# A change to a kernel

A Trainium2 kernel in Tile. Each change is traced through the code before it is run; then its result is given, and at the end why.

## The inputs

From the reference program:

~~~python
D_MODEL = 1024
BATCH = 1
SEQ = 512
DEPTH = 1
HEAD_DIM = 64
SB_HEADS = 8
DIL_PAIRS = ((128, 1), (512, 4), (2048, 16))
DIL_HEADS_PER_GROUP = 4
DIL_HEADS = DIL_HEADS_PER_GROUP * len(DIL_PAIRS)
SB_WIDTH = SB_HEADS * HEAD_DIM
DIL_WIDTH = DIL_HEADS * HEAD_DIM
DIL_OUT_WIDTH = DIL_HEADS_PER_GROUP * HEAD_DIM
IN_WIDTH = 3 * SB_WIDTH + 3 * DIL_WIDTH + 2 * D_MODEL
D_FF = ((8 * D_MODEL + 3 * 256 - 1) // (3 * 256)) * 256
Q_BLOCK = 128
RMS_EPS = 1e-6
ALIBI_MAX_BIAS = 8.0
SPLITS = tuple(int(c) for c in np.cumsum([SB_WIDTH, SB_WIDTH, SB_WIDTH, DIL_WIDTH, DIL_WIDTH, DIL_WIDTH, D_MODEL]))
kernel_name = "hybrid_stickbreak_dilated_gated"
_drawn_inputs = setup_inputs
def setup_inputs(seed: int = 0) -> dict:
    key = jax.random.key(seed)
    ks = jax.random.split(key, 11)
    f32 = jnp.float32
    def nrm(k, shape, fan_in):
        return jax.random.normal(k, shape, f32) * (fan_in ** -0.5)
    return {
        "x": jax.random.normal(ks[0], (BATCH, SEQ, D_MODEL), f32),
        "norm_mix_g": 1.0 + 0.01 * jax.random.normal(ks[1], (DEPTH, D_MODEL), f32),
        "w_in": nrm(ks[2], (DEPTH, D_MODEL, IN_WIDTH), D_MODEL),
        "w_sb_up": nrm(ks[3], (DEPTH, SB_WIDTH, D_MODEL), SB_WIDTH),
        "w_dil_up": nrm(ks[4], (DEPTH, DIL_OUT_WIDTH, D_MODEL), DIL_OUT_WIDTH),
        "w_out": nrm(ks[5], (DEPTH, D_MODEL, D_MODEL), D_MODEL),
        "norm_ffn_g": 1.0 + 0.01 * jax.random.normal(ks[6], (DEPTH, D_MODEL), f32),
        "w_ffn_in": nrm(ks[7], (DEPTH, D_MODEL, 2 * D_FF), D_MODEL),
        "w_ffn_out": nrm(ks[8], (DEPTH, D_FF, D_MODEL), D_FF),
        "norm_final_g": 1.0 + 0.01 * jax.random.normal(ks[9], (D_MODEL,), f32),
    }
def setup_inputs(seed=0):
    import zlib
    import numpy as np
    out = dict(_drawn_inputs(seed))
    spreads = {}
    factors = {'norm_mix_g': 8.0, 'norm_ffn_g': 7.821, 'norm_final_g': 5.701}
    for name, (base, spread) in spreads.items():
        noise = np.random.default_rng([zlib.crc32(name.encode()), seed]).standard_normal(out[name].shape)
        drawn = base * np.exp(spread * noise) if base else spread * noise
        out[name] = __import__('jax').numpy.asarray(drawn.astype(out[name].dtype))
    for name, factor in factors.items():
        out[name] = (out[name] * factor).astype(out[name].dtype)
    return out
~~~

## The kernel

This version passes the check below.

~~~python
import math
from contextlib import ExitStack, nullcontext
import concourse.bass as bass
import concourse.bass_isa as bass_isa
import concourse.tile as tile
from concourse import mybir
from concourse._compat import with_exitstack
from concourse.masks import make_identity
F32 = mybir.dt.float32
F32R = mybir.dt.float32r
BF16 = mybir.dt.bfloat16
AF = mybir.ActivationFunctionType
ALU = mybir.AluOpType
P = 128
S = 512
D = 1024
KD = D // P
DFF = 2816
KF = DFF // P
EPS = 1e-6
NEG = -(2.0 ** 100)
NOSYNC = mybir.DependencyInfo(mybir.DependencyClass.NoSync, mybir.DependencyReason.SCHED_ONLY)
BANKS = {"proj": 2, "att": 3}
RAW, NQ, N4, N2, NS = 3, 16, 9, 6, 4
@with_exitstack
def trunk_kernel(ctx, tc, xT, gains, w_in, w_up, w_o, w_f, w_d, bias, out):
    nc = tc.nc
    V, A, G, T = nc.vector, nc.scalar, nc.gpsimd, nc.tensor
    cp = ctx.enter_context(tc.tile_pool(name="cp", bufs=1))
    wp = ctx.enter_context(tc.tile_pool(name="wp", bufs=3))
    xp = ctx.enter_context(tc.tile_pool(name="xp", bufs=1))
    pp = ctx.enter_context(tc.tile_pool(name="pp", bufs=2, space=bass.MemoryType.PSUM))
    def pair(name):
        return pp.tile([P, 2, S], F32, tag="att", name=name, bufs=BANKS["att"])
    def bank(tag, name):
        if tag == "proj":
            return pp.tile([P, S], F32, tag=tag, name=name, bufs=BANKS[tag])
        return pair(name)[:, 0, :]
    warm = cp.tile([P, P], BF16)
    V.memset(warm, 0.0)
    pw = bank("proj", "warm")
    for _ in range(9):
        T.matmul(pw, warm, warm.unsqueeze(1).to_broadcast([P, 4, P]), start=True, stop=True)
    A.preload_act_table_set("natural_log_exp_and_others")
    chunks = []
    def add_chunks(ap, n, per):
        for i in range(n):
            chunks.append((ap[i], per))
    add_chunks(w_in, 46, 1024)
    add_chunks(w_up, 8, 768)
    add_chunks(w_o, 8, 1024)
    add_chunks(w_f, 44, 1024)
    for f in range(KD):
        for o, n in ((0, 1024), (1024, 1024), (2048, 768)):
            chunks.append((w_d[f][:, o:o + n], n))
    raws, parts = {}, {}
    state = {"dma": 0, "split": 0}
    def dma_chunk(i):
        ap, n = chunks[i]
        r = wp.tile([P, 1024], F32, tag="raw", name=f"raw{i}", bufs=RAW)
        nc.sync.dma_start(out=r[:, :n], in_=ap)
        raws[i] = r
    def split_chunk(i):
        n = chunks[i][1]
        r = raws.pop(i)
        hi = wp.tile([P, 1024], F32R, tag="whi", name=f"whi{i}")
        lo = wp.tile([P, 1024], F32R, tag="wlo", name=f"wlo{i}")
        A.copy(hi[:, :n], r[:, :n])
        V.tensor_tensor(out=lo[:, :n], in0=r[:, :n], in1=hi[:, :n].bitcast(F32), op=ALU.subtract)
        parts[i] = (hi, lo)
    def weights(i, ahead=2):
        with tc.high_priority() if i > 4 else nullcontext():
            while state["split"] <= min(i + ahead, len(chunks) - 1):
                j = state["split"]
                while state["dma"] <= min(j + 2, len(chunks) - 1):
                    dma_chunk(state["dma"])
                    state["dma"] += 1
                split_chunk(j)
                state["split"] += 1
        return parts[i]
    def mm3(ps, shi, slo, mhi, mlo, first, last):
        T.matmul(ps, shi, mhi, start=first, stop=False)
        T.matmul(ps, shi, mlo, start=False, stop=False)
        T.matmul(ps, slo, mhi, start=False, stop=last)
    def split_to(hi, lo, src):
        A.copy(hi, src)
        V.tensor_tensor(out=lo, in0=src, in1=hi.bitcast(F32), op=ALU.subtract)
    xh, xl = [], []
    sqp = ctx.enter_context(tc.tile_pool(name="sqp", bufs=2))
    gt = cp.tile([P, 24], F32)
    nc.gpsimd.dma_start(out=gt, in_=gains)
    def norm_split(k, x, gcol, hi, lo):
        g = gt[:, gcol + k:gcol + k + 1]
        i = A.mul(hi, x, g)
        V.scalar_tensor_tensor(out=lo, in0=x, scalar=g, in1=hi.bitcast(F32), op0=ALU.mult, op1=ALU.subtract)
        return i
    def norm_square(k, x, acc, name):
        sq = acc if k == 0 else sqp.tile([P, S], F32, tag="sq", name=f"sq{name}_{k}")
        A.activation(sq, x, AF.Square)
        if k:
            G.tensor_tensor(out=acc, in0=acc, in1=sq, op=ALU.add)
    attp = tc.tile_pool(name="attp", bufs=1)
    ap_ = attp.__enter__()
    def wide(name, dt=F32):
        return ap_.tile([P, 2, S], dt, tag="t4", name=name, bufs=N4)
    def small(name, dt=F32):
        return ap_.tile([P, S], dt, tag="t2", name=name, bufs=N2)
    acc1 = cp.tile([P, S], F32, tag="acc", name="acc1")
    for i in range(2):
        raws[i] = wp.tile([P, 1024], F32, tag="raw", name=f"raw{i}", bufs=RAW)
        parts[i] = tuple(wp.tile([P, 1024], F32R, tag=f"w{t}", name=f"w{t}{i}") for t in ("hi", "lo"))
    state.update(dma=2, split=2)
    xw = []
    for k in range(KD):
        if k % 2 == 0:
            cs = slice(k * P, (k + 2) * P)
            for i in range(2):
                nc.sync.dma_start(out=raws[i][:, cs], in_=w_in[i][:, cs])
                if i == 0:
                    xw.append(wide(f"x{k // 2}"))
                    nc.sync.dma_start(out=xw[-1][:, 0, :], in_=xT[k])
        else:
            nc.sync.dma_start(out=xw[-1][:, 1, :], in_=xT[k])
    for k in range(KD):
        cs = slice(k * P, (k + 2) * P)
        if k % 2 == 0:
            split_to(parts[0][0][:, cs], parts[0][1][:, cs], raws[0][:, cs])
        hi = xp.tile([P, S], F32R, tag=f"xh{k}", name=f"xh{k}")
        lo = xp.tile([P, S], F32R, tag=f"xl{k}", name=f"xl{k}")
        last_split = norm_split(k, xw[k // 2][:, k % 2, :], 0, hi, lo)
        if k % 2 == 0:
            split_to(parts[1][0][:, cs], parts[1][1][:, cs], raws[1][:, cs])
        xh.append(hi)
        xl.append(lo)
    with tc.high_priority():
        for x in xw:
            i = A.activation(x, x, AF.Square)
            tc.add_manual_dep(i.ins, last_split.ins.name, NOSYNC, reason="issue order")
        V.tensor_tensor(out=xw[0], in0=xw[0], in1=xw[1], op=ALU.add)
        V.tensor_tensor(out=xw[2], in0=xw[2], in1=xw[3], op=ALU.add)
        V.tensor_tensor(out=xw[0], in0=xw[0], in1=xw[2], op=ALU.add)
        V.tensor_tensor(out=acc1, in0=xw[0][:, 0, :], in1=xw[0][:, 1, :], op=ALU.add)
    ident = cp.tile([P, P], F32)
    make_identity(nc, ident)
    idb = cp.tile([P, P], BF16)
    V.tensor_copy(idb, ident)
    ones = cp.tile([P, P], F32)
    G.memset(ones, 1.0)
    mh = cp.tile([P, 8], F32)
    G.memset(mh, -0.5)
    tri0 = small("tri0")[:, :P]
    G.memset(tri0, -1.0)
    G.affine_select(out=tri0, in_=tri0, pattern=[[-1, P]], compare_op=ALU.is_ge, fill=0.0, base=0, channel_multiplier=1)
    tri = cp.tile([P, P], F32R)
    V.tensor_copy(tri, tri0)
    mask0 = small("mask0")[:, :2 * P].rearrange("p (a b) -> p a b", a=2)
    G.memset(mask0, NEG)
    G.affine_select(out=mask0, in_=mask0, pattern=[[0, 2], [-1, P]], compare_op=ALU.is_ge, fill=0.0, base=0, channel_multiplier=1)
    mask = cp.tile([P, 2, P], BF16)
    V.tensor_copy(mask, mask0)
    def blk(t, kind, c):
        if kind == 0:
            return t[:, c * P:(c + 1) * P]
        return t.rearrange("p (i c) -> p c i", c=4)[:, c, :]
    def row_factors(acc, sq, n, name):
        ps = bank("att", f"ss{name}")
        for t in (acc, sq):
            for j in range(n if t is not None else 0):
                T.matmul(ps[:, j:j + 1], blk(t, j // 4, j % 4), ones[:, 0:1], start=t is acc and j == 0,
                         stop=t is sq or sq is None, skip_group_check=True)
        ms = cp.tile([P, 8], F32, tag="ms", name=f"ms{name}")
        i = V.tensor_scalar(out=ms[:, :n], in0=ps[:, :n], scalar1=1.0 / D, scalar2=EPS, op0=ALU.mult, op1=ALU.add)
        r = cp.tile([P, 8], F32, tag="r", name=f"r{name}")
        G.tensor_tensor(out=r[:, :n], in0=ms[:, :n], in1=mh[:, :n], op=ALU.pow)
        return r, i
    def broadcast_rows(r, c0, n, name):
        dg = sqp.tile([P, S], F32, tag="sq", name=f"dg{name}")
        for c in range(n):
            d = dg[:, c * P:(c + 1) * P]
            if c % 2:
                A.mul(d, ident, r[:, c:c + 1])
            else:
                V.tensor_scalar_mul(d, ident, r[:, c:c + 1])
        ps = bank("att", f"rb{name}")
        T.matmul(ps[:, :n * P], ones, dg[:, :n * P], start=True, stop=True)
        return ps
    ticks, steps = [0], []
    def start(gen, after=0):
        steps.append([ticks[0] + after, gen])
    def tick(n=1):
        ticks[0] += n
        for s in list(steps):
            if (s[0]() if callable(s[0]) else ticks[0] >= s[0]):
                try:
                    w = next(s[1])
                    s[0] = w if callable(w) else ticks[0] + w
                except StopIteration:
                    steps.remove(s)
    rows = {}
    def row_steps():
        with tc.high_priority():
            rows["r1"], _ = row_factors(acc1, None, 8, "1")
        yield 7
        with tc.high_priority():
            rbp = broadcast_rows(rows["r1"], 0, 4, "1")
            rows["rb"] = cp.tile([P, S], F32, tag="rb", name="rb1")
            V.tensor_copy(rows["rb"], rbp)
    ci = [0]
    def next_weights(ahead=2):
        w = weights(ci[0], ahead)
        ci[0] += 1
        return w
    def product(ps, mh_, ml_, w, nk, first=True, last=True, k0=0):
        hi, lo = w
        for k in range(nk):
            cs = slice(k * P, (k + 1) * P)
            mm3(ps, hi[:, cs], lo[:, cs], mh_[k0 + k], ml_[k0 + k], first and k == 0, last and k == nk - 1)
            tick()
    def proj_feature(name, scale=None, ps=None, blocks=False):
        if ps is None:
            ps = bank("proj", f"pj{name}")
            product(ps, xh, xl, next_weights(), KD)
        rb = rows["rb"]
        o = ap_.tile([P, S], F32, tag="qk", name=name, bufs=NQ)
        view = (lambda t, out=False: t.rearrange("p (c i) -> p i c" if out else "p (i c) -> p i c", c=4)) if blocks else (lambda t, out=False: t)
        with tc.high_priority():
            if scale is None:
                V.tensor_tensor(out=view(o, True), in0=view(ps), in1=view(rb), op=ALU.mult)
            else:
                V.scalar_tensor_tensor(out=view(o, True), in0=view(ps), scalar=scale, in1=view(rb), op0=ALU.mult, op1=ALU.mult)
        return o
    def proj_token(name, kind, wide_, pairs=0):
        v = ap_.tile([P, 4, wide_], F32, tag=name, name=name)
        nk = 1024 // wide_
        if wide_ == 512:
            banks = []
            for i in range(pairs):
                p = pair(f"pv{name}{i}")
                banks += [p[:, 0, :], p[:, 1, :]]
            banks += [bank("proj", f"pv{name}{c}") for c in range(len(banks), 4)]
            order = [(j, c) for j in range(KD // nk) for c in range(4)]
            w = {}
        else:
            w = {0: next_weights(), 1: next_weights(1)}
            order = [(j, c) for c in range(4) for j in range(KD // nk)]
            banks = {}
        for j, c in order:
            if j not in w:
                w[j] = next_weights()
            if c not in banks if wide_ != 512 else False:
                banks[c] = bank("proj", f"pv{name}{c}")
            ps = banks[c][:, :wide_]
            whi, wlo = w[j]
            for i in range(nk):
                k = j * nk + i
                cs = slice(i * wide_, (i + 1) * wide_)
                mm3(ps, blk(xh[k], kind, c), blk(xl[k], kind, c), whi[:, cs], wlo[:, cs], k == 0, k == KD - 1)
                tick()
            if j == KD // nk - 1:
                with tc.high_priority():
                    A.mul(v[:, c, :], ps, rows["r1"][:, 4 * kind + c:4 * kind + c + 1])
        return v
    o_hi, o_lo = {}, {}
    def split_out(i, name, src):
        if i < 4:
            hi = ap_.tile([P, S], F32R, tag=f"oh{name}", name=f"oh{name}")
            lo = ap_.tile([P, S], F32R, tag=f"ol{name}", name=f"ol{name}")
        else:
            hi, lo = (ap_.tile([P, S], F32R, tag="st", name=f"o{t}{name}", bufs=NS) for t in "hl")
        split_to(hi, lo, src)
        o_hi[i], o_lo[i] = hi, lo
    hs = [slice(0, 64), slice(64, 128)]
    def sb_pair(n, q, k, v, hb, done):
        def scores(name, parts):
            ps = pair(f"z{n}{name}")
            for i, (a, o) in enumerate(parts):
                for h in range(2):
                    T.matmul(ps[:, h, o:o + S - a * P], k[hs[h], a * P:(a + 1) * P], q[hs[h], a * P:], start=i == 0, stop=False, skip_group_check=True)
            for h in range(2):
                diag = ps[:, h, :].rearrange("p (a b) -> p a b", b=P)
                diag = diag[:, 0:4:3, :] if len(parts) == 2 else diag[:, 0:1, :]
                T.matmul(diag, idb, mask[:, :len(parts)], start=False, stop=False, skip_group_check=True)
            return ps
        def breaks(name, ps, w):
            new = wide if w == S else lambda nm, dt=F32: small(nm, dt).rearrange("p (h q) -> p h q", h=2)
            ps = ps[:, :, :w]
            t, hi, lo = new(f"t{n}{name}"), new(f"h{n}{name}", F32R), new(f"l{n}{name}", F32R)
            A.activation(t, ps, AF.Abs)
            A.activation(t, t, AF.Exp, scale=-1.0)
            A.activation(t, t, AF.Ln, bias=1.0)
            V.scalar_tensor_tensor(out=t, in0=ps, scalar=0.0, in1=t, op0=ALU.max, op1=ALU.add)
            split_to(hi, lo, t)
            return ps, t, hi, lo, lambda: new(f"e{n}{name}")
        def weigh(ps, t, hi, lo, new):
            for m in (hi, lo):
                for h in range(2):
                    T.matmul(ps[:, h, :], tri, m[:, h, :], start=False, stop=m is lo, skip_group_check=True)
            e = new()
            A.activation(e, ps, AF.Exp)
            return e
        def side(o, lhs, rhs, first):
            for h in range(2):
                T.matmul(o[hs[h]], lhs(h), rhs[:, h, :], start=first, stop=False, skip_group_check=True)
        bx = breaks("x", scores("x", [(1, 0), (3, 384)]), S)
        yield 2
        by = breaks("y", scores("y", [(2, 0)]), 256)
        yield 2
        bz = breaks("z", scores("z", [(0, 0)]), S)
        yield 10
        ex = weigh(*bx)
        yield 3
        ey = weigh(*by)
        yield 4
        ez = weigh(*bz)
        val = lambda a: lambda h: v()[:, a, (hb + h) * 64:(hb + h + 1) * 64]
        one = lambda h: ones[:, :64]
        yield lambda: v() is not None
        pb = pair(f"b{n}")
        side(pb[:, 1, 0:384], one, bx[1][:, :, 0:384], True)
        side(pb[:, 1, 384:512], one, bx[1][:, :, 384:512], False)
        side(pb[:, 0, 256:512], one, by[1], True)
        f = wide(f"f{n}").rearrange("p a b -> p (a b)")[:, 256:1024]
        A.activation(f, pb.rearrange("p a b -> p (a b)")[:, 256:1024], AF.Exp, scale=-1.0)
        side(pb[:, 0, 0:256], val(2), ey, False)
        done.append(n)
        yield 3
        pa = pair(f"a{n}")
        side(pa[:, 1, 0:384], val(1), ex[:, :, 0:384], True)
        side(pa[:, 1, 384:512], val(3), ex[:, :, 384:512], False)
        side(pa[:, 0, :], val(0), ez, True)
        o = small(f"o{n}")
        A.copy(o[:, :P], pa[:, 0, :P])
        V.tensor_tensor(out=o[:, P:], in0=pa[:, 0, P:], in1=f[:, 256:640], op=ALU.mult)
        V.tensor_tensor(out=o[:, P:], in0=pa[:, 1, 0:384], in1=o[:, P:], op=ALU.add)
        V.tensor_tensor(out=o[:, 256:], in0=o[:, 256:], in1=f[:, 0:256], op=ALU.mult)
        V.tensor_tensor(out=o[:, 256:], in0=pb[:, 0, 0:256], in1=o[:, 256:], op=ALU.add)
        V.tensor_tensor(out=o[:, 384:], in0=o[:, 384:], in1=f[:, 640:768], op=ALU.mult)
        V.tensor_tensor(out=o[:, 384:], in0=pa[:, 1, 384:512], in1=o[:, 384:], op=ALU.add)
        split_out(n, f"s{n}", o)
    def by_token(t):
        return t.rearrange("p h (c i) -> p h i c", c=4)
    def by_block(t):
        return t.rearrange("p h (i c) -> p h i c", c=4)
    def dil_pair(n, q, k, v):
        cb = [slice(c * P, (c + 1) * P) for c in range(4)]
        tl = [None] * 4
        for g in (1, 2, 0, 3):
            ps = pair(f"d{n}{g}")
            gq, c0 = g % 3, g // 3
            for c in range(c0, 4):
                for h in range(2):
                    T.matmul(ps[:, h, cb[c]], k[gq][hs[h], cb[c - c0]], q[gq][hs[h], cb[c]], start=True, stop=True)
            tl[g] = wide(f"p{n}{g}")
            vt = lambda y: y[:, :, c0 * P:].rearrange("p h (c i) -> p h c i", i=P)
            V.tensor_tensor(out=vt(tl[g]), in0=vt(ps), in1=bt[:, 2 * n:2 * n + 2, g, :].unsqueeze(2).to_broadcast([P, 2, 4 - c0, P]), op=ALU.add)
            yield 4
        t0, t1, t2, t3 = tl
        m, mb = wide(f"m{n}"), wide(f"mb{n}")
        V.tensor_tensor(out=mb, in0=t1, in1=t2, op=ALU.max)
        V.tensor_tensor(out=by_block(m), in0=by_block(t0), in1=by_token(mb), op=ALU.max)
        V.tensor_tensor(out=m[:, :, P:], in0=m[:, :, P:], in1=t3[:, :, P:], op=ALU.max)
        flat = lambda y: y.rearrange("p h s -> p (h s)")
        G.partition_all_reduce(flat(mb), flat(m), P, bass_isa.ReduceOp.max)
        for g in (1, 2, 0, 3):
            t = tl[g]
            if g in (1, 2):
                V.tensor_tensor(out=by_token(t), in0=by_token(t), in1=by_block(mb), op=ALU.subtract)
                A.activation(t, t, AF.Exp)
            else:
                s = slice(P * (g // 3), S)
                V.tensor_tensor(out=t[:, :, s], in0=t[:, :, s], in1=mb[:, :, s], op=ALU.subtract)
                A.activation(t[:, :, s], t[:, :, s], AF.Exp)
        V.tensor_tensor(out=m, in0=t1, in1=t2, op=ALU.add)
        V.tensor_tensor(out=by_block(mb), in0=by_block(t0), in1=by_token(m), op=ALU.add)
        V.tensor_tensor(out=mb[:, :, P:], in0=mb[:, :, P:], in1=t3[:, :, P:], op=ALU.add)
        yield 36
        yield lambda: v() is not None
        pn = pair(f"n{n}")
        for g in (1, 2, 0, 3):
            o = pn[:, int(g in (1, 2)), :]
            for c in range(g // 3, 4):
                for h in range(2):
                    cl = (2 * n + h) * 64
                    T.matmul(o[hs[h], cb[c]], v()[g % 3][:, c - g // 3, cl:cl + 64], tl[g][hs_all, h, cb[c]],
                             start=g < 2 and c == 0, stop=g > 1 and c == 3, skip_group_check=True)
        pl = bank("att", f"dl{n}")
        for h in range(2):
            T.matmul(pl[hs[h]], ones[:, :64], mb[:, h, :], start=True, stop=True)
        rl, nb = small(f"rl{n}"), small(f"nb{n}")
        A.copy(nb, pn[:, 1, :])
        V.reciprocal(rl, pl)
        nt = small(f"nt{n}")
        one = lambda t: t.unsqueeze(1)
        V.tensor_tensor(out=by_block(one(nt)), in0=by_block(one(pn[:, 0, :])), in1=by_token(one(nb)), op=ALU.add)
        V.tensor_tensor(out=rl, in0=nt, in1=rl, op=ALU.mult)
        split_out(4 + n, f"d{n}", rl)
    hs_all = slice(0, P)
    vals = {}
    done = []
    bt = None
    def sb_all():
        for n in range(4):
            yield lambda: f"k{n}" in vals
            yield 4
            yield from sb_pair(n, vals[f"q{n}"], vals[f"k{n}"], lambda: vals.get("vs"), 2 * n, done)
    def dil_all():
        nonlocal bt
        yield lambda: len(done) == 4
        bt = ap_.tile([P, 4, 512], F32, tag="vs", name="bt").rearrange("p a (b c) -> p a b c", b=4)
        nc.gpsimd.dma_start(out=bt.rearrange("p a b c -> p (a b c)"), in_=bias)
        yield 12
        for n in range(2):
            yield lambda: f"dk{n}2" in vals
            yield 4
            yield from dil_pair(n, [vals[f"dq{n}{g}"] for g in range(3)], [vals[f"dk{n}{g}"] for g in range(3)], lambda: vals.get("vd"))
    def project(n):
        vals[f"q{n}"] = proj_feature(f"sq{n}", 0.125)
        vals[f"k{n}"] = proj_feature(f"sk{n}")
    def project_dil(n):
        for g in range(3):
            vals[f"dq{n}{g}"] = proj_feature(f"dq{g}{n}", 0.125, blocks=g > 0)
            vals[f"dk{n}{g}"] = proj_feature(f"dk{g}{n}", blocks=g > 0)
    first = [bank("proj", f"first{i}") for i in range(2)]
    w = [next_weights(1 - i) for i in range(2)]
    for j in range(KD):
        for i in range(2):
            cs = slice(j * P, (j + 1) * P)
            mm3(first[i], w[i][0][:, cs], w[i][1][:, cs], xh[j], xl[j], j == 0, j == KD - 1)
    def first_steps():
        yield from row_steps()
        vals["q0"] = proj_feature("sq0", 0.125, first[0])
        vals["k0"] = proj_feature("sk0", None, first[1])
    start(first_steps(), 10)
    start(sb_all())
    start(dil_all())
    vals["vs"] = proj_token("vs", 0, 512, 2)
    project(1)
    project(2)
    project_dil(0)
    project(3)
    vd = [proj_token("vd0", 0, 256)]
    v12 = proj_token("vd12", 1, 512, 1)
    vals["vd"] = vd + [v12[:, :, 0:256], v12[:, :, 256:512]]
    project_dil(1)
    gs, gd = [], []
    for f in range(KD):
        gs.append(proj_feature(f"gs{f}"))
        gd.append(proj_feature(f"gd{f}"))
    while steps:
        tick()
    mhi, mlo = [], []
    for f in range(KD):
        whi, wlo = next_weights()
        pu = pair(f"up{f}")
        p1, p2 = pu[:, 0, :], pu[:, 1, :]
        product(p1, o_hi, o_lo, (whi, wlo), 4)
        product(p2, o_hi, o_lo, (whi[:, 512:], wlo[:, 512:]), 2, k0=4)
        A.activation(gs[f], gs[f], AF.Sigmoid)
        A.activation(gd[f], gd[f], AF.Sigmoid)
        V.tensor_tensor(out=gs[f], in0=p1, in1=gs[f], op=ALU.mult)
        V.tensor_tensor(out=gd[f], in0=p2, in1=gd[f], op=ALU.mult)
        V.tensor_tensor(out=gs[f], in0=gs[f], in1=gd[f], op=ALU.add)
        hi = xp.tile([P, S], F32R, tag=f"xh{f}", name=f"mh{f}")
        lo = xp.tile([P, S], F32R, tag=f"xl{f}", name=f"ml{f}")
        split_to(hi, lo, gs[f])
        mhi.append(hi)
        mlo.append(lo)
    attp.__exit__(None, None, None)
    fp = ctx.enter_context(tc.tile_pool(name="fp", bufs=1))
    x2, uh, ul = [], [], []
    acc2 = cp.tile([P, S], F32, tag="acc", name="acc2")
    xall = fp.tile([P, KD, S], F32)
    for f in range(KD):
        x = xall[:, f, :]
        nc.gpsimd.dma_start(out=x, in_=xT[f])
        ps = bank("proj", f"po{f}")
        product(ps, mhi, mlo, next_weights(), KD)
        V.tensor_tensor(out=x, in0=ps, in1=x, op=ALU.add)
        hi = fp.tile([P, S], F32R, tag=f"uh{f}", name=f"uh{f}")
        lo = fp.tile([P, S], F32R, tag=f"ul{f}", name=f"ul{f}")
        norm_split(f, x, 8, hi, lo)
        norm_square(f, x, acc2, "2")
        x2.append(x)
        uh.append(hi)
        ul.append(lo)
    with tc.high_priority():
        r2, _ = row_factors(acc2, None, 4, "2")
        rbp2 = broadcast_rows(r2, 0, 4, "2")
        rb2 = cp.tile([P, S], F32, tag="rb", name="rb2")
        V.tensor_copy(rb2, rbp2)
    hh, hl = [], []
    for i in range(KF):
        pf = pair(f"pf{i}")
        product(pf[:, 0, :], uh, ul, next_weights(), KD)
        product(pf[:, 1, :], uh, ul, next_weights(), KD)
        ab = fp.tile([P, 2, S], F32, tag="fab", name=f"fab{i}", bufs=2)
        V.tensor_tensor(out=ab, in0=pf, in1=rb2.unsqueeze(1).to_broadcast([P, 2, S]), op=ALU.mult)
        a = ab[:, 0, :]
        A.activation(a, a, AF.Silu)
        V.tensor_tensor(out=a, in0=a, in1=ab[:, 1, :], op=ALU.mult)
        if i < KD:
            hi = xp.tile([P, S], F32R, tag=f"xh{i}", name=f"hh{i}")
            lo = xp.tile([P, S], F32R, tag=f"xl{i}", name=f"hl{i}")
        else:
            hi = fp.tile([P, S], F32R, tag=f"hh{i}", name=f"hh{i}")
            lo = fp.tile([P, S], F32R, tag=f"hl{i}", name=f"hl{i}")
        split_to(hi, lo, a)
        hh.append(hi)
        hl.append(lo)
    acc3 = cp.tile([P, S], F32, tag="acc", name="acc3")
    def finish_block(f, ps, cs):
        x = x2[f][:, cs]
        added = V.tensor_tensor(out=x, in0=ps[:, cs], in1=x, op=ALU.add)
        if f < KD - 1:
            sq = acc3 if f == 0 else sqp.tile([P, S], F32, tag="sq", name=f"sq3_{f}")
            A.activation(sq, x, AF.Square)
            if f:
                G.tensor_tensor(out=acc3, in0=acc3, in1=sq, op=ALU.add)
        else:
            A.activation(lsq[:, cs], x, AF.Square)
        A.mul(x, x, gt[:, 16 + f:17 + f])
        return added
    for f in range(KD - 1):
        ps = bank("proj", f"pd{f}")
        for j, nk in ((0, 8), (8, 8), (16, 6)):
            product(ps, hh, hl, next_weights(), nk, j == 0, j == 16, k0=j)
        finish_block(f, ps, slice(0, S))
    ws = [next_weights(2 - j) for j in range(3)]
    lsq = sqp.tile([P, S], F32, tag="sq", name="lsq")
    hs = S // 2
    def scale_rows(cs, rb3, rs3, parts, after=()):
        for i, (eng, f, n) in enumerate(parts):
            y = xall[:, f:f + n, cs]
            if eng is G:
                for j in range(n):
                    G.tensor_tensor(out=y[:, j], in0=y[:, j], in1=rs3, op=ALU.mult)
                continue
            op = V.tensor_tensor(out=y, in0=y, in1=rb3[:, :hs].unsqueeze(1).to_broadcast([P, n, hs]), op=ALU.mult)
            if after:
                tc.add_manual_dep(op.ins, after[min(i // 2, len(after) - 1)].ins.name, NOSYNC, reason="issue order")
        for _, f, n in parts:
            nc.sync.dma_start(out=out[f:f + n, :, cs].rearrange("f p t -> p f t"), in_=xall[:, f:f + n, cs])
    pending = None
    for half in range(2):
        cs = slice(half * hs, (half + 1) * hs)
        ps = bank("proj", f"pd7{half}")
        for w, j, nk in zip(ws, (0, 8, 16), (8, 8, 6)):
            product(ps[:, cs], [t[:, cs] for t in hh], [t[:, cs] for t in hl], w, nk, j == 0, j == 16, k0=j)
        added = finish_block(KD - 1, ps, cs)
        if half:
            pw = bank("proj", "warm2")
            for _ in range(4):
                T.matmul(pw, warm, warm.unsqueeze(1).to_broadcast([P, 4, P]), start=True, stop=True)
        r3, ms3 = row_factors(acc3[:, cs], lsq[:, cs], 2, f"3{half}")
        rb3 = broadcast_rows(r3, 0, 2, f"3{half}")
        rs3 = sqp.tile([P, S], F32, tag="sq", name=f"rs3{half}")[:, :hs]
        A.copy(rs3, rb3[:, :hs])
        if half:
            scale_rows(*pending, [(V, 0, 2), (V, 2, 2), (V, 4, 2), (G, 6, 2)], after=(added, ms3))
            scale_rows(cs, rb3, rs3, [(V, 0, 1), (V, 1, 2), (V, 3, 2), (G, 6, 2), (V, 5, 1)])
        pending = (cs, rb3, rs3)
def _layout(inputs, np):
    def feature(w, cols):
        k = w.shape[0] // P
        return w[:, cols].reshape(k, P, P).transpose(1, 0, 2).reshape(P, k * P)
    def token(w, wide):
        n = D * wide // (P * 1024)
        return list(w.reshape(n, D // (P * n), P, wide).transpose(0, 2, 1, 3).reshape(n, P, 1024))
    def fb(c0, i):
        return slice(c0 + i * P, c0 + (i + 1) * P)
    w = inputs["w_in"][0]
    ch = []
    def sb(n):
        return [feature(w, fb(0, n)), feature(w, fb(512, n))]
    def dil(n):
        return [feature(w, fb(c, 2 * g + n)) for g in range(3) for c in (1536, 2304)]
    ch += sb(0) + token(w[:, 1024:1536], 512) + sb(1) + sb(2) + dil(0) + sb(3)
    ch += token(w[:, 3072:3328], 256) + token(w[:, 3328:3840], 512) + dil(1)
    for f in range(KD):
        ch.append(feature(w, fb(3840, f)))
        ch.append(feature(w, fb(4864, f)))
    wf, wd = inputs["w_ffn_in"][0], inputs["w_ffn_out"][0]
    fch = []
    for i in range(KF):
        fch.append(feature(wf, fb(0, i)))
        fch.append(feature(wf, fb(DFF, i)))
    up = [np.concatenate([feature(inputs["w_sb_up"][0], fb(0, f)), feature(inputs["w_dil_up"][0], fb(0, f))], axis=1) for f in range(KD)]
    gains = [inputs[n].reshape(KD, P).transpose(1, 0) for n in ("norm_mix_g", "norm_ffn_g", "norm_final_g")]
    return {
        "in_xT_dram": inputs["x"][0].transpose(1, 0).reshape(KD, P, S),
        "in_gains_dram": np.concatenate(gains, axis=1),
        "in_w_in_dram": np.stack(ch),
        "in_w_up_dram": np.stack(up),
        "in_w_out_dram": np.stack([feature(inputs["w_out"][0], fb(0, f)) for f in range(KD)]),
        "in_w_ffn_in_dram": np.stack(fch),
        "in_w_ffn_out_dram": np.stack([feature(wd, fb(0, f)) for f in range(KD)]),
    }
def _alibi(np):
    slopes = np.exp2(-8.0 * np.arange(1, 13, dtype=np.float32) / np.float32(12)).astype(np.float32)
    kk, qq = np.arange(P)[:, None], np.arange(P)[None, :]
    t = np.zeros((P, 4, 4, P), np.float32)
    for h in range(4):
        same = (kk % 4) == (qq % 4)
        cases = [
            (slopes[h], qq - kk, qq >= kk, 1),
            (slopes[4 + h], qq - kk, qq >= kk, 4),
            (slopes[8 + h], qq // 4 - kk // 4, same & (qq >= kk), 16),
            (slopes[h], P + qq - kk, kk >= qq, 1),
        ]
        for g, (sl, dist, ok, dil) in enumerate(cases):
            t[:, h, g, :] = np.where(ok, -(sl * (dist * dil).astype(np.float32)), np.float32(-1e30))
    return t.reshape(P, 16 * P)
def kernel(**inputs):
    import numpy as np
    import concourse.bacc as bacc
    from concourse.bass_utils import run_bass_kernel_spmd
    inputs = {n: np.asarray(a) for n, a in inputs.items()}
    arrays = {n: np.ascontiguousarray(a) for n, a in _layout(inputs, np).items()}
    arrays["in_bias_dram"] = _alibi(np)
    nc = bacc.Bacc("TRN2", target_bir_lowering=False, num_devices=1)
    args = [nc.dram_tensor(n, a.shape, mybir.dt.from_np(a.dtype), kind="ExternalInput").ap() for n, a in arrays.items()]
    args.append(nc.dram_tensor("out_0_dram", (KD, P, S), F32, kind="ExternalOutput").ap())
    with tile.TileContext(nc, schedule_with_timeline_sim=True) as tc:
        trunk_kernel(tc, *args)
    r = run_bass_kernel_spmd(nc, [arrays], core_ids=[0])
    got = r.results[0]["out_0_dram"]
    return np.ascontiguousarray(got.reshape(D, S).transpose(1, 0)).reshape(1, S, D)
~~~

## The check

Each version is built for the chip and then run in the instruction-level simulator with its race detector on. The run must end, and the outputs must be finite and agree with the reference within bounds. A version can fail by a data race, a semaphore race, a deadlock, NaN or inf, wrong values, a read of memory that it has not written, or a refusal by the build. The simulator fills memory that was never written with NaN and refuses most reads of bytes that still belong to an earlier tile. Tile gives a tile its slot at its first write; tiles of one tag take their slots in the order in which the code first writes them, while other ready work may be reordered; a deadlock over slots is found when the kernel is built.

## Change 1, to the kernel above

~~~diff
--- before.py
+++ after.py
@@ -420,6 +420,8 @@
         for g in range(3):
             vals[f"dq{n}{g}"] = proj_feature(f"dq{g}{n}", 0.125, blocks=g > 0)
             vals[f"dk{n}{g}"] = proj_feature(f"dk{g}{n}", blocks=g > 0)
+    order = tc.manual_schedule(engines={mybir.EngineType.PE})
+    order.__enter__()
     first = [bank("proj", f"first{i}") for i in range(2)]
     w = [next_weights(1 - i) for i in range(2)]
     for j in range(KD):
@@ -448,6 +450,7 @@
         gd.append(proj_feature(f"gd{f}"))
     while steps:
         tick()
+    order.__exit__(None, None, None)
     mhi, mlo = [], []
     for f in range(KD):
         whi, wlo = next_weights()
~~~

### Trace

1. Hunk 1 adds `order = tc.manual_schedule(engines={mybir.EngineType.PE})` and `order.__enter__()` ahead of `first = [...]`. Hunk 2 adds `order.__exit__(None, None, None)` after `while steps: tick()`. No tile, shape, index or operand changes. What alters is the order of TensorE instructions between the two points, among them the first projections, all token and feature projections, the matmuls of `row_factors` and `broadcast_rows` called there, and every matmul of `sb_pair` and `dil_pair`. The tags those matmuls fill are "proj" (2 slots) and "att" (3 slots of two banks).

2. Meaning of the new call. Its body is not printed. Its name and its `engines` argument say that TensorE is issued as the code writes it, while other engines remain free. The Trainium skill does not say how the call works. Under that reading, a TensorE instruction waiting for a slot holds back every TensorE instruction written after it.

3. PSUM space: `[P, 2, S]` F32 is 4 KiB, so three "att" tiles take 6 banks and two "proj" tiles take 2, filling the 8 banks given by the Trainium skill's PSUM page. There is no fourth "att" slot.

4. Who holds "att" during the `vs` projection? `proj_token("vs", 0, 512, 2)` runs `for i in range(pairs): p = pair(...)`, so pvvs0 holds c=0,1 and pvvs1 holds c=2,3. The fill to four banks is `range(4, 4)`, which adds nothing. With nk = 1024 // 512 = 2, `order` has j = 0..3 with c = 0..3, two `tick()` calls per entry, 32 ticks in all. First writes come before tick 1 (pvvs0) and after tick 4 (pvvs1). The evacuation `A.mul(v[:, c, :], ps, ...)` stands under `if j == KD // nk - 1`, so only at j=3: after tick 26 for c=0, 28 for c=1, 30 and 32 for the others. pvvs0 is held until the step after tick 28 and pvvs1 until after tick 32.

5. Generators by hand. The `first` loop calls `mm3` without `tick`, so ticks start at 0 with `start(first_steps(), 10)`. At tick 1, `sb_all` yields its test for "k0" and `dil_all` its test for four done. At tick 10, `row_factors` takes the third "att" slot for ss1 and then yields 7. Does that already jam? Its reader is the `V.tensor_scalar` into `ms`, on VectorE, needing no later matmul; the slot comes back. At tick 17, `broadcast_rows` takes the slot for rb1, read by `V.tensor_copy(rows["rb"], rbp)`; it comes back too. The same step sets `q0` and `k0` from the two "proj" banks.

6. Still at tick 17, `sb_all` finds "k0" and yields 4. At tick 21, `scores("x", ...)` writes z0x into the third slot, then yields 2. Its last uses are in `weigh(*bx)`, where `T.matmul(ps[:, h, :], tri, ...)` adds to it and `A.activation(e, ps, AF.Exp)` reads it. That step comes after yields of 2, 2 and 10, at tick 35.

7. At tick 23, `scores("y", [(2, 0)])` calls `pair("z0y")` and its first matmul needs an "att" slot. Tick 23 lies at j=2, c=3, i=0. Holders: pvvs0 (awaits j=3 matmuls, ticks 25 to 28), pvvs1 (to tick 32), z0x (to tick 35). Can any be freed without a TensorE instruction written after z0y? pvvs0 needs its j=3 products, written later. pvvs1 needs c=3, i=1 of j=2 and then j=3, also later. z0x needs the `tri` matmuls, later still. None can.

8. Does something outside the block let those matmuls pass? Before the change, ready TensorE work could overtake: the `vs` products could run ahead of z0y, the evacuation would free pvvs0, and z0y would take it. `tc.high_priority()` around `A.mul` only ranks ScalarE work whose inputs are missing. With TensorE pinned, z0y waits for pvvs0's release, the release waits for the j=3 matmuls, and they wait behind z0y. The cycle is closed.

9. Remaining places. The weight ring: splits run on ScalarE and VectorE, which stay unpinned, and their `raw`, `whi` and `wlo` slots follow code order. No earlier stop appears there. `order.__exit__` comes before the merge loop, so the FFN part is untouched.

10. Weighing: no data race or changed value arises, since operands and dependencies are the same. The first fault met is the "att" cycle at z0y, certain on every schedule that keeps TensorE in written order, and slot cycles are found during the build. The remaining doubt is the unseen body of `manual_schedule`. The forecast is a deadlock.

Verdict before the run: it deadlocks (chance of passing: 7 in 100).

### Result

The version deadlocked.

~~~text
DeadlockException: Deadlock detected!
Tile whi7_411 (needed by I-413, InstTensorCopy from kernel.py::68) is waiting for a slot of tag 'whi' of pool 'wp' (bufs=3); all of that tag's slots are held by whi4_265, whi5_295, whi6_338.
Tile raw10_458 (needed by I-459, InstDMACopy from kernel.py::61) is waiting for a slot of tag 'raw' of pool 'wp' (bufs=3); all of that tag's slots are held by raw7_293, raw8_336, raw9_409.
Tile z0y_392 (needed by I-393, InstMatmult from kernel.py::278) is waiting for a slot of tag 'att' of pool 'pp' (bufs=3); all of that tag's slots are held by pvvs0_245, pvvs1_246, z0x_370.
If the tiles on a line above must be live at the same time, raise bufs= for their tag or give some of them another tag.
  line 626, in kernel: with tile.TileContext(nc, schedule_with_timeline_sim=True) as tc:
~~~

## Trying a fix

Step 7 found it: z0y_392 waits for an "att" slot (bufs=3) held by pvvs0_245, pvvs1_246 and z0x_370; the "whi" and "raw" lines are the weight ring queued behind. The repair must write the score matmuls after the `vs` products, TensorE staying pinned.

~~~diff
--- before.py
+++ after.py
@@ -434,5 +434,5 @@
         vals["k0"] = proj_feature("sk0", None, first[1])
     start(first_steps(), 10)
-    start(sb_all())
+    start(sb_all(), 32)
     start(dil_all())
     vals["vs"] = proj_token("vs", 0, 512, 2)
~~~

`sb_all` first runs at tick 32, so z0x, z0y and z0z come at ticks 37, 39 and 41, after the last `vs` product. Pair 2 ends at tick 122 and pair 3 keeps ticks 133 to 158, before pvvd12 is written after tick 160; "att" then needs at most three slots in written order. Counts for "t4", "t2" and "qk" stay within 9, 6 and 16. The remaining risk is unprinted behaviour of `manual_schedule`. Chance of passing: 88 in 100.

The patched version passed the check.

The run confirms that the patch cures the fault with TensorE pinned over the whole range; the patched version was not run on a chip. "The repair must write the score matmuls after the `vs` products" is too strong: z0x can stay at tick 21 if z0y and z0z wait for the two `vs` pairs. The patch gives up the overlap of pair 0's scores with that projection. A longer `yield` before z0y would do that; no such version was run.

## Why change 1 failed

The rule is in the stated slot rules and the message together: a tile that waits for a slot stops the build when all holders are released only by work ordered behind its first write. Before the change, ready TensorE work could be reordered, so the j=3 products of `vs` could run ahead of the second score tile, and their `A.mul` gave the slot back.

On a chip. The build stops while the instructions are being ordered, so no program exists and nothing reaches a chip.

The trace in hindsight. The forecast of the trace was right, and by the real cause: steps 4 to 8 decided it, and their counts hold. Step 2 rested on the unprinted body of `manual_schedule`; the failing run bears out its reading that a waiting TensorE instruction holds back those written after it. Step 9 saw no earlier stop in the weight ring, which stands, but it did not foresee that whi7 and raw10 would be stuck as well. The patched version keeps all three lines of the change and edits only the tick at which `sb_all` starts, which fits the cause.

To carry over. When a change pins one engine to code order, list for each tag that its instructions first write the tiles live at each such first write, and check that enough holders can be released without an instruction of the pinned engine that is written after the one that needs the slot. A release on an engine that is not pinned may be written later, if it does not depend on such an instruction.
